# A change to a kernel

A Trainium2 kernel in raw Bass. Each change is traced through the code before it is run; then its result is given, and at the end why.

## The inputs

From the reference program:

~~~python
D_MODEL = 1024
BATCH = 1
SEQ = 256
DEPTH = 2
D_FF = 2816
MLA_HEADS = 4
MLA_Q_LORA = 384
MLA_KV_LORA = 256
MLA_NOPE = 128
MLA_ROPE = 64
MLA_V = 128
MLA_W = MLA_HEADS * MLA_V
MLSTM_HEADS = 4
MLSTM_DH = 128
MLSTM_W = MLSTM_HEADS * MLSTM_DH
MLSTM_CONV = 4
RET_HEADS = 4
RET_DH = 128
RET_W = RET_HEADS * RET_DH
N_BRANCH = 3
Q_BLOCK = 128
CHUNK = 128
ROPE_THETA = 10000.0
NORM_EPS = 1e-5
NEG_INF = -1e30
DN_ALPHA = (2 * DEPTH) ** 0.25
DN_BETA = (8 * DEPTH) ** -0.25
IN_SPLITS = (MLA_Q_LORA, MLA_KV_LORA, MLA_ROPE,
             MLSTM_W, MLSTM_W, MLSTM_W,
             MLSTM_HEADS, MLSTM_HEADS, MLSTM_W,
             RET_W, RET_W, RET_W, RET_W,
             N_BRANCH * D_MODEL)
IN_COLS = sum(IN_SPLITS)
kernel_name = 'hybrid_mla_mlstm_retention_macaron_deepnorm'
~~~

The reference program's inputs, by name, type and shape:

~~~text
x: float32 [1, 256, 1024]
positions: int32 [1, 256]
ffn1_w_gate: float32 [2, 1024, 2816]
ffn1_w_up: float32 [2, 1024, 2816]
ffn1_w_down: float32 [2, 2816, 1024]
ln1_g: float32 [2, 1024]
ln1_b: float32 [2, 1024]
w_in: float32 [2, 1024, 7880]
mla_q_norm_g: float32 [2, 384]
mla_w_uq: float32 [2, 384, 768]
mla_kv_norm_g: float32 [2, 256]
mla_w_ukv: float32 [2, 256, 1024]
mlstm_conv_w: float32 [2, 4, 1024]
mlstm_conv_b: float32 [2, 1024]
mlstm_gate_b: float32 [2, 8]
mlstm_norm_g: float32 [2, 512]
ret_norm_g: float32 [2, 512]
w_br_mla: float32 [2, 512, 1024]
w_br_mlstm: float32 [2, 512, 1024]
w_br_ret: float32 [2, 512, 1024]
gate_b: float32 [2, 3, 1024]
w_out: float32 [2, 1024, 1024]
ln2_g: float32 [2, 1024]
ln2_b: float32 [2, 1024]
ffn2_w_gate: float32 [2, 1024, 2816]
ffn2_w_up: float32 [2, 1024, 2816]
ffn2_w_down: float32 [2, 2816, 1024]
ln3_g: float32 [2, 1024]
ln3_b: float32 [2, 1024]
~~~

## The kernel

This version passes the check below. Parts that the changes do not touch are left out, as marked.

~~~python
from contextlib import ExitStack
import concourse.bass as bass
import numpy as np
from concourse import mybir
F32 = mybir.dt.float32
F32R = mybir.dt.float32r
I32 = mybir.dt.int32
ALU = mybir.AluOpType
ACT = mybir.ActivationFunctionType
AX = mybir.AxisListType
P = 128
DEPTH, SEQ, D_MODEL, D_FF = 2, 256, 1024, 2816
TT = SEQ // P
KC = D_MODEL // P
HEADS, DH = 4, 128
ROPE = 64
Q_LORA, KV_LORA = 384, 256
QC, VC = Q_LORA // P, KV_LORA // P
# ... lines 19 to 21 left out
MLA_SCALE = (DH + ROPE) ** -0.5
HEAD_SCALE = DH ** -0.5
# ... lines 24 to 27 left out
UNIT = 2048
RING = 5
# ... lines 30 to 37 left out
LINE = 64
C_MQ, C_MV, C_GATES, C_MO = 704, 1728, 2240, 2248
C_RQ, C_RK, C_RV, C_RG, C_GL = 2760, 3272, 3784, 4296, 4808
PARAM_SIZES = dict(ln_g=24, ln_b=24, q_g=QC, kv_g=VC, conv_w=CONV * 8, conv_b=8, ml_g=4, rt_g=4,
# ... lines 42 to 46 left out
CONST_SIZES = dict(ident=P, ones=P, mask=384, pmask=384, decay=HEADS * 384, sel=HEADS * P,
# ... lines 48 to 59 left out
def constants():
# ... lines 61 to 71 left out
    for h in range(HEADS):
# ... lines 73 to 78 left out
    for n, half in enumerate((DH // 2, ROPE // 2)):
# ... lines 80 to 85 left out
def build(nc, a):
    ctx = ExitStack()
    at = [nc.sbuf_base]
    def place(name, shape, dt, offset):
        return nc.alloc_sbuf_tensor_at(name, shape, dt, offset=offset)
    def sb(name, shape, dt=F32):
        nbytes = 4 * int(np.prod(shape[1:]))
        t = place(name, shape, dt, region(nbytes, LINE if nbytes >= 512 else 32))
        return t
    def region(nbytes, line=LINE):
        start = at[0] + line - 1 & -line
        at[0] = start + nbytes
        return start
    def sem(name):
        return ctx.enter_context(nc.semaphore(name))
    cst = sb("cst", [P, NCONST])
    par_all = sb("par_all", [P, DEPTH, NPAR])
    tables = sb("tables", [P, 4, SEQ])
    cos_r, sin_r, cos_m, sin_m = (tables[:, n, :] for n in range(4))
    r_raw = region(4 * RING * UNIT)
    raw, wlo = place("raw", [P, RING, UNIT], F32, r_raw), place("wlo", [P, RING, UNIT], F32R, r_raw)
    whi = sb("whi", [P, RING, UNIT], F32R)
# ... lines 108 to 113 stand in the diff
    rstd = sb("rstd", [P, TT])
    shift = sb("shift", [P, TT])
    mx = sb("mx", [P, HEADS, 2])
# ... lines 117 to 125 stand in the diff
    hhi = place("hhi", [P, 2 * SEQ], F32R, r_u2 + 4096)
    hlo = place("hlo", [P, 2 * SEQ], F32R, r_u2 + 6144)
    z = place("z", [P, TT, D_MODEL], F32, r_u2)
    hhi_last = place("hhi_last", [P, 2 * SEQ], F32R, r_u2 + 8192)
    hlo_last = place("hlo_last", [P, 2 * SEQ], F32R, r_u2 + 10240)
    gsum = place("gsum", [P, 2 * SEQ], F32, r_u2 + 12288)
    usum = place("usum", [P, 2 * SEQ], F32, r_u2 + 14336)
# ... lines 133 to 145 stand in the diff
    rows_all = place("rows_all", [P, 2 * SEQ], F32, r_rows + 3072)
    row_m = rows_all[0:HEADS, :]
    hst = place("hst", [P, 4, 4, 6], F32, r_rows)
    hmv = place("hmv", [P, 4, 4, 2], F32, r_rows + 384)
    hsd = place("hsd", [P, 4, 4], F32, r_rows + 512)
# ... lines 151 to 163 stand in the diff
    q_nope = place("q_nope", [P, HEADS, SEQ], F32, r_b + 1024)
# ... lines 165 to 171 stand in the diff
    ml_v = place("ml_v", [P, TT, HEADS, DH + 1], F32, r_mv)
    gate = place("gate", [P, 4, SEQ], F32, r_mv)
    rq = place("rq", [P, HEADS, SEQ], F32, r_rq)
    rk = place("rk", [P, HEADS, SEQ], F32, r_rk)
    pos_i = place("pos_i", [P, SEQ], I32, r_y)
    pos_f = place("pos_f", [P, SEQ], F32, r_y + 1024)
    ang = place("ang", [P, SEQ], F32, r_y + 2048)
    turns = place("turns", [P, SEQ], F32, r_y + 3072)
    whole = place("whole", [P, SEQ], F32, r_y + 4096)
    ps = ctx.enter_context(nc.psum_tensor("ps", [P, 8, 512], F32))
# ... lines 182 to 184 left out
    def par_col(l, name, n):
        o = PARAM_AT[name] + n
        return par_all[:, l, o:o + 1]
    ident, ones = C("ident"), C("ones")
    square_loaded, const_loaded = sem("square_loaded"), sem("const_loaded")
    x_loaded, out_stored = [sem(f"x_loaded{t}") for t in range(TT)], sem("out_stored")
    w_loaded = [sem(f"w_loaded{s}") for s in range(RING)]
    c2_loaded = sem("c2_loaded")
    w_hi, w_lo, w_used = sem("w_hi"), sem("w_lo"), sem("w_used")
# ... lines 194 to 213 left out
    rot_copied, rot_parts, rotated = sem("rot_copied"), sem("rot_parts"), sem("rotated")
# ... lines 215 to 217 left out
    mo_ready, rg_ready = sem("mo_ready"), sem("rg_ready")
    s_done, s_masked, s_max, s_negmax = sem("s_done"), sem("s_masked"), sem("s_max"), sem("s_negmax")
    s_exp, s_rsum, s_probs = sem("s_exp"), sem("s_rsum"), sem("s_probs")
    p_turned, p_copied, mla_done = sem("p_turned"), sem("p_copied"), sem("mla_done")
    f_pre, f_abs, f_exp, f_log = sem("f_pre"), sem("f_abs"), sem("f_exp"), sem("f_log")
    log_f, g_row_ready, a_row_ready, m_row_ready = sem("log_f"), sem("g_row"), sem("a_row"), sem("m_row")
    gm_row_ready, floor_ready, a_turned, a_copied = sem("gm_row"), sem("floor_row"), sem("a_turned"), sem("a_copied")
    bc_done, bc_copied, decay_arg, decay_ready = sem("bc_done"), sem("bc_copied"), sem("decay_arg"), sem("decay_ready")
    ml_scored, ml_probs, ml_summed = sem("ml_scored"), sem("ml_probs"), sem("ml_summed")
# ... lines 227 to 233 stand in the diff
    def done_no(n):
        return n + 1
    def load_no(n):
        own = [l * U_LAYER + MIX_BASE + 4 for l in range(DEPTH)]
        return n // RING + 1 - sum(c <= n and c % RING == n % RING for c in own)
    def w_low(n):
        return wlo[:, n % RING, 0:size_of(n)]
# ... lines 241 to 248 left out
    def tile_no(stage, t):
        return stage * TT + t + 1
    def half_no(stage, t, half):
        return (stage * TT + t) * 2 + half + 1
    MIX_SIZE = ([2048] * 4 + [KC * C2] + [2048] * 4 + [QC * 384] * 2 + [VC * 1024]
# ... lines 254 to 257 left out
    def flat(ap):
        return ap.rearrange("p a b -> p (a b)")
# ... lines 260 to 263 left out
    PROJ = ["c0", "c1", "c2", "qk0", "qk1", "qk2", "qk3", "qn0", "qr", "qn1", "kn0", "kn1", "v0", "v1",
            "rq0", "rq1", "rk0", "rk1", "rv0", "rv1", "mo0", "mo1", "rg0", "rg1"]
    SMALL = ["rms", "S0", "S1", "T0", "T1", "pv0", "S2", "S3", "pv1", "T2", "T3", "bc0"]
    BANK = {n: 4 + i % 4 for i, n in enumerate(PROJ)} | {n: i % 4 for i, n in enumerate(SMALL)}
# ... lines 268 to 274 left out
    def _(sp):
# ... lines 276 to 280 left out
        def load(n, src, shape):
            if n >= RING:
                sp.wait_ge(w_used, done_no(n - RING))
            sp.dma_start(raw[:, n % RING, 0:int(np.prod(shape))].rearrange("p (a b) -> p a b", a=shape[0]), src)\
              .then_inc(w_loaded[n % RING], 16)
        def chunks(src):
            return src.rearrange("(k p) n -> p k n", p=P)
        def load_in(l, m, lo, n):
            load(l * U_LAYER + MIX_BASE + m, chunks(a["w_in"][l, :, lo:lo + n]), (KC, n))
        def load_half(l, m, lo, half):
            rows = slice(half * D_MODEL // 2, (half + 1) * D_MODEL // 2)
            load(l * U_LAYER + MIX_BASE + m, chunks(a["w_in"][l, rows, lo:lo + 512]), (KC // 2, 512))
        def ffn(l, w):
            base = l * U_LAYER + FFN_BASE[w]
            wg, wu, wd = (a[f"ffn{w + 1}_w_{n}"] for n in ("gate", "up", "down"))
            def cols(src, f):
                return chunks(src[l, :, f * FB:(f + 1) * FB])
            def rows(f):
                return chunks(wd[l, f * FB:(f + 1) * FB, :])
            if l == w == 0:
                for n, src in enumerate((cols(wg, 0), cols(wu, 0))):
                    dst = raw[:, n, :].rearrange("p (a b) -> p a b", a=KC)
                    sp.dma_start(dst[:, 0:KC // 2, :], src[:, 0:KC // 2, :]).then_inc(half_loaded[n], 16)
                    sp.dma_start(dst[:, KC // 2:, :], src[:, KC // 2:, :]).then_inc(w_loaded[n], 16)
                    if n == 0:
                        load_x(1)
            else:
                load(base, cols(wg, 0), (KC, FB))
                load(base + 1, cols(wu, 0), (KC, FB))
            for j in range(1, NF):
                load(base + 3 * j - 1, cols(wg, j), (KC, FB))
                load(base + 3 * j, cols(wu, j), (KC, FB))
                load(base + 3 * j + 1, rows(j - 1), (2, D_MODEL))
            load(base + 3 * NF - 1, rows(NF - 1), (2, D_MODEL))
        def mixer(l):
# ... lines 316 to 322 left out
            dst = raw[:, n % RING, 0:KC * C2].rearrange("p (a b) -> p a b", a=KC)
            for c0, lo, width in ((0, 512, 192), (192, C_GATES, 32), (C2 - HEADS, C_GATES + HEADS, HEADS)):
                sp.dma_start(dst[:, :, c0:c0 + width], chunks(a["w_in"][l, :, lo:lo + width]))\
                  .then_inc(c2_loaded, 16)
            for i in range(4):
                load_in(l, 5 + i, C_MQ + 256 * i, 256)
            for i in range(2):
                load(m0 + 9 + i, chunks(a["mla_w_uq"][l, :, 384 * i:384 * i + 384]), (QC, 384))
# ... lines 331 to 337 stand in the diff
            for b in range(3):
                for h in range(2):
                    for i in range(2):
                        load_in(l, 22 + 6 * b + 3 * h + i, C_GL + b * D_MODEL + 512 * h + 256 * i, 256)
                    load(m0 + 24 + 6 * b + 3 * h, chunks(a["w_br"][l, b, :, 512 * h:512 * h + 512]), (HEADS, 512))
            for i in range(MIX_OUT):
# ... lines 344 to 349 left out
        for i, dst in enumerate((g_row, b_row)):
            sp.dma_start(dst[:, :], a["ln_rows"][DEPTH - 1, 2, i, :].partition_broadcast(P)).then_inc(rows_loaded, 16)
        for half in range(2 * TT):
            t, part = half // 2, slice(512 * (half % 2), 512 * (half % 2) + 512)
            sp.wait_ge(out_ready, half + 1)
            sp.dma_start(a["out"][0, t * P:(t + 1) * P, part], z[:, t, part]).then_inc(out_stored, 16)
        sp.wait_ge(out_stored, 2 * TT * 16)
    @block.gpsimd
    def _(pool):
# ... lines 359 to 365 left out
        for n in range(4):
# ... lines 367 to 369 left out
            pool.tensor_scalar(ang[:, :], pos_f[:, :], C("invf", 1, n // 2), None, ALU.mult).then_inc(angle_step, 1)
            pool.wait_ge(angle_step, s0 + 1)
            pool.tensor_scalar(turns[:, :], ang[:, :], 1 / TWO_PI, quarter, ALU.mult, ALU.add).then_inc(angle_step, 1)
# ... lines 373 to 375 left out
            pool.tensor_scalar(turns[:, :], turns[:, :], ROUND, None, ALU.subtract).then_inc(angle_step, 1)
            for i, part in enumerate((PI_A, PI_B, PI_C)):
                pool.wait_ge(angle_step, s0 + 4 + 2 * i)
                pool.tensor_scalar(whole[:, :], turns[:, :], part, None, ALU.mult).then_inc(angle_step, 1)
                pool.wait_ge(angle_step, s0 + 5 + 2 * i)
                pool.tensor_tensor(ang[:, :], ang[:, :], whole[:, :], ALU.subtract).then_inc(angle_step, 1)
# ... lines 382 to 386 left out
        for n in (1, 3):
            pool.tensor_scalar(tables[:, n, :], tables[:, n, :], C("sign", 1, n // 2), None,
                               ALU.mult).then_inc(sign_ready, 1)
    @block.scalar
    def _(act):
# ... lines 392 to 397 left out
        def ffn(l, w):
            base = l * U_LAYER + FFN_BASE[w]
            nth = nth_ffn(l, w)
            def tile_silu(t):
# ... lines 402 to 405 left out
                act.activation(silu[:, t * SEQ:(t + 1) * SEQ], ps[:, TILE_BANK[t], 0:SEQ], ACT.Silu).then_inc(tok_silu, 1)
# ... lines 407 to 411 left out
            def silu_of(j):
# ... lines 413 to 417 left out
                act.activation(silu[:, :], gsum[:, :], ACT.Silu).then_inc(silu_done, 1)
# ... lines 419 to 437 left out
        def scale_x(stage, t):
            act.wait_ge(rows_turned, half_no(stage, t, 1))
            tok = slice(t * P, (t + 1) * P)
            for k in range(4, KC):
                src = ps[:, 5, (k - 4) * P:(k - 3) * P]
                if stage == 0:
                    last = act.activation(xf[:, k, tok], src, ACT.Copy)
                else:
                    l, w = (stage - 1) // 3, (stage - 1) % 3
                    last = act.activation(xf[:, k, tok], src, ACT.Identity, bias=par_col(l, "ln_b", 8 * w + k),
                                          scale=par_col(l, "ln_g", 8 * w + k))
            last.then_inc(x_upper, 1)
        def layer_norm(l, w):
            turn = l * 3 + w
            act.activation(warm[:, :], C("eps", 1), ACT.Sqrt)
            for t in range(TT):
# ... lines 454 to 462 left out
        def mixer(l):
            m0 = l * U_LAYER + MIX_BASE
            def copy(dst, job, lo=0, n=512, func=ACT.Copy, src=slice(0, P)):
                return act.activation(dst, ps[src, BANK[job], lo:lo + n], func)
            def swap(job, half):
                copy(rot[:, :], job)
                for p0 in range(0, P, half):
                    p1 = p0 ^ half
                    last = copy(rot_sw[p0:p0 + half, :], job, src=slice(p1, p1 + half))
# ... lines 472 to 478 left out
            def pt_copy(h):
                act.wait_ge(p_turned, l * 4 + (h + 1))
                copy(pt[:, h % 2, :], f"T{h}", 0, 384).then_inc(p_copied, 1)
            def bc_copy(p):
                act.wait_ge(bc_done, l * 2 + (p + 1))
                copy(flat(bc[:, 2 * p:2 * p + 2, :]), f"bc{p}").then_inc(bc_copied, 1)
# ... lines 485 to 490 stand in the diff
                               bias=C("eps", 1)).then_inc(h_std, 1)
            hi(m0 + 2)
            hi(m0 + 3)
            if l == 0:
                act.wait_ge(sign_ready, 2)
                act.activation(tables[:, :, :], tables[:, :, :], ACT.Sin).then_inc(sin_ready, 1)
# ... lines 497 to 499 left out
            copy(flat(lat[:, 0:2, :]), "c0").then_inc(lat_copied, 1)
            hi(m0 + 6)
            act.wait_ge(w_used, done_no(m0 + 3))
            copy(flat(lat[:, 2:4, :]), "c1").then_inc(lat_copied, 1)
            hi(m0 + 7)
            act.wait_ge(w_used, done_no(m0 + 4))
            copy(lat[:, 4, :], "c2", 0, SEQ).then_inc(lat_copied, 1)
            for p0 in (0, ROPE):
                copy(rot[p0:p0 + ROPE, 0:SEQ], "c2", SEQ, SEQ, src=slice(0, ROPE))
            for i in range(4):
                p0, p1 = 32 * i, 32 * (1 - i % 2)
                last = copy(rot_sw[p0:p0 + 32, 0:SEQ], "c2", SEQ, SEQ, src=slice(p1, p1 + 32))
            last.then_inc(rot_copied, 1)
            act.activation(row_i[:, :], ps[ROPE:ROPE + HEADS, BANK["c2"], SEQ:], ACT.Identity,
                           bias=par_col(l, "i_b", 0)[ROPE:ROPE + HEADS, :])
            act.activation(row_f[:, :], ps[96:96 + HEADS, BANK["c2"], SEQ:], ACT.Identity,
                           bias=par_col(l, "f_b", 0)[96:96 + HEADS, :]).then_inc(f_pre, 1)
# ... lines 517 to 527 left out
            copy(flat(q_nope[:, 0:2, :]), "qn0").then_inc(q_copied, 1)
            act.wait_ge(w_used, done_no(m0 + 10))
            act.wait_ge(rotated, l * 6 + 1)
            swap("qr", 32).then_inc(rot_copied, 1)
            copy(flat(q_nope[:, 2:4, :]), "qn1").then_inc(q_copied, 1)
            hi(m0 + 13)
            act.wait_ge(k_done, l + 1)
            copy(flat(k_nope[:, 0:2, :]), "kn0").then_inc(k_copied, 1)
            copy(flat(k_nope[:, 2:4, :]), "kn1").then_inc(k_copied, 1)
            hi(m0 + 14)
            act.wait_ge(conv_tap, l * 32 + 16)
            act.activation(ml_qk[:, 0:4, :], ml_qk[:, 0:4, :], ACT.Silu).then_inc(qk_silu, 1)
# ... lines 540 to 545 left out
            act.activation(row_t[:, :], row_t[:, :], ACT.Ln, bias=C("one")[0:HEADS, :]).then_inc(f_log, 1)
            act.wait_ge(conv_tap, l * 32 + 32)
            act.activation(ml_qk[:, 4:8, :], ml_qk[:, 4:8, :], ACT.Silu).then_inc(qk_silu, 1)
# ... lines 549 to 555 left out
            swap("rq0", 64).then_inc(rot_copied, 1)
# ... lines 557 to 561 left out
            swap("rq1", 64).then_inc(rot_copied, 1)
# ... lines 563 to 569 left out
            swap("rk0", 64).then_inc(rot_copied, 1)
            decay(0)
            decay(1)
            hi(m0 + 19)
            act.wait_ge(w_used, done_no(m0 + 15))
            act.wait_ge(rotated, l * 6 + 5)
            swap("rk1", 64).then_inc(rot_copied, 1)
            hi(m0 + 20)
            bc_copy(1)
            hi(m0 + 21)
# ... lines 580 to 597 stand in the diff
                for h in range(2):
                    for i in range(3):
                        hi(m0 + 26 + 6 * b + 3 * h + i)
                        if i == 2:
                            continue
                        act.wait_ge(w_used, done_no(m0 + 22 + 6 * b + 3 * h + i))
                        act.wait_ge(branch_added, turn * 4 + (2 + i if h else 1))
                        if b == h == 0:
                            act.wait_ge(ml_summed, l * 4 + 4)
                        for c in range(2):
                            last = act.activation(gate[:, 2 * i + c, :], ps[:, GATE_BANK[i], c * SEQ:(c + 1) * SEQ],
                                                  ACT.Sigmoid, bias=par_col(l, "gate_b", KC * b + 4 * h + 2 * i + c))
# ... lines 610 to 612 left out
        def hi_half(n, half):
            part = slice(half * UNIT // 2, (half + 1) * UNIT // 2)
            act.wait_ge(w_loaded[n] if half else half_loaded[n], 16)
            act.activation(whi[:, n, part], raw[:, n, part], ACT.Copy).then_inc(w_hi if half else half_hi, 1)
# ... lines 617 to 634 left out
    def _(dve):
        def lo(n):
            dve.wait_ge(w_hi, done_no(n))
            dve.tensor_tensor(w_low(n), raw[:, n % RING, 0:size_of(n)], whi[:, n % RING, 0:size_of(n)].bitcast(F32),
                              ALU.subtract).then_inc(w_lo, 1)
        def ffn(l, w):
            base = l * U_LAYER + FFN_BASE[w]
            nth = nth_ffn(l, w)
            def tile_product(t):
# ... lines 644 to 648 left out
                part = slice(t * SEQ, (t + 1) * SEQ)
                dve.scalar_tensor_tensor(out=hid[:, part], in0=ps[:, TILE_BANK[t] + 1, 0:SEQ], scalar=0.5 / ALPHA,
                                         in1=silu[:, part], op0=ALU.mult, op1=ALU.mult).then_inc(tok_hid, 1)
            def tile_split():
# ... lines 653 to 655 left out
                dve.tensor_tensor(hlo[:, :], ps[:, FFN_UP + 1, :], hhi[:, :].bitcast(F32), ALU.subtract).then_inc(hid_lo, 1)
# ... lines 657 to 660 left out
            def product(j):
# ... lines 662 to 672 left out
                dve.scalar_tensor_tensor(out=hid[:, :], in0=up, scalar=0.5 / ALPHA, in1=silu[:, :],
                                         op0=ALU.mult, op1=ALU.mult).then_inc(prod_done, 1)
            def split(j):
# ... lines 676 to 681 left out
                dve.tensor_tensor(dst_lo[:, :], hid[:, :], dst_hi[:, :].bitcast(F32),
                                  ALU.subtract).then_inc(hid_lo, 1)
# ... lines 684 to 700 left out
        def split_x(stage, t, half):
            part, tok = slice(4 * half, 4 * half + 4), slice(t * P, (t + 1) * P)
            dve.tensor_copy(xhi[:, part, tok], xf[:, part, tok]).then_inc(x_hi, 1)
            dve.wait_ge(x_hi, half_no(stage, t, half))
            dve.tensor_tensor(xlo[:, part, tok], xf[:, part, tok], xhi[:, part, tok].bitcast(F32),
                              ALU.subtract).then_inc(x_ready, 1)
        def scale_x(stage, t):
            dve.wait_ge(rows_turned, half_no(stage, t, 0))
            tok = slice(t * P, (t + 1) * P)
            if stage == 0:
                last = dve.tensor_copy(xf[:, 0:4, tok], ps[:, 4, :].rearrange("p (k n) -> p k n", k=4))
            else:
                l, w = (stage - 1) // 3, (stage - 1) % 3
                for k in range(4):
                    last = dve.tensor_scalar(xf[:, k, tok], ps[:, 4, k * P:(k + 1) * P], par_col(l, "ln_g", 8 * w + k),
                                             par_col(l, "ln_b", 8 * w + k), ALU.mult, ALU.add)
# ... lines 717 to 719 left out
        def layer_norm(l, w):
# ... lines 721 to 728 left out
            def aggregate(t):
                dve.wait_ge(ln_stats, turn * 4 + (2 * t + 2))
                dve.bn_aggr(mv[:, t, :], flat(stats[:, t, :, :])).then_inc(ln_var, 1)
# ... lines 732 to 735 left out
            def store_rows(t):
                dve.wait_ge(rows_loaded, 32)
                dve.wait_ge(ln_var, tile_no(turn, t))
                for c in range(2):
                    if c:
                        invert(t)
                    part = slice(512 * c, 512 * c + 512)
                    dve.scalar_tensor_tensor(out=z[:, t, part], in0=ps[:, 2 * t + c, :], scalar=mv[:, t, 0:1],
                                             in1=g_row[:, part], op0=ALU.subtract, op1=ALU.mult).then_inc(rows_scaled, 1)
                for c in range(2):
                    part = slice(512 * c, 512 * c + 512)
                    dve.wait_ge(rows_scaled, 2 * t + c + 1)
                    dve.scalar_tensor_tensor(out=z[:, t, part], in0=z[:, t, part], scalar=rstd[:, t:t + 1],
                                             in1=b_row[:, part], op0=ALU.mult, op1=ALU.add).then_inc(out_ready, 1)
            def normalise(t):
                dve.scalar_tensor_tensor(out=shift[:, t:t + 1], in0=mv[:, t, 0:1], scalar=-1.0, in1=rstd[:, t:t + 1],
                                         op0=ALU.mult, op1=ALU.mult).then_inc(ln_shift, 1)
                dve.tensor_scalar(z[:, t, 0:512], ps[:, 2 * t, :], mv[:, t, 0:1], rstd[:, t:t + 1],
                                  ALU.subtract, ALU.mult).then_inc(rows_lo, 1)
# ... lines 755 to 777 left out
        def mixer(l):
            m0 = l * U_LAYER + MIX_BASE
            def stt(out, in0, scalar, op0, in1, op1):
                return dve.scalar_tensor_tensor(out=out, in0=in0, scalar=scalar, in1=in1, op0=op0, op1=op1)
            def rotate(r, dst, cos, sin, n=2):
# ... lines 783 to 786 left out
                dve.wait_ge(rot_copied, l * 6 + (r + 1))
                dve.tensor_tensor(wide(rot), wide(rot), factors[0], ALU.mult)
                dve.tensor_tensor(wide(rot_sw), wide(rot_sw), factors[1], ALU.mult).then_inc(rot_parts, 1)
                dve.wait_ge(rot_parts, l * 6 + (r + 1))
                if dst is None:
                    for i in range(2):
                        r_h = slice(ROPE * i, ROPE * i + ROPE)
                        last = dve.tensor_tensor(q_rope[r_h, i::2, :], wide(rot)[r_h], wide(rot_sw)[r_h], ALU.add)
                    last.then_inc(rotated, 1)
                else:
                    dve.tensor_tensor(dst, wide(rot), wide(rot_sw), ALU.add).then_inc(rotated, 1)
            def conv(i):
                dve.wait_ge(conv_copied, l * 4 + (i + 1))
                dve.wait_ge(conv_pad, l + 1)
                for n, tap in enumerate(range(CONV - 1, -1, -1)):
                    for c, j in enumerate((2 * i, 2 * i + 1)):
                        col = par_col(l, "conv_w", 8 * tap + j)
                        shifted = conv_in[:, j, tap:tap + SEQ]
                        if n == 0:
                            dve.tensor_scalar(ml_qk[:, j, :], shifted, col, par_col(l, "conv_b", j),
                                              ALU.mult, ALU.add).then_inc(conv_tap, 1)
                        else:
                            dve.wait_ge(conv_tap, l * 32 + (8 * i + 2 * (n - 1) + c + 1))
                            stt(ml_qk[:, j, :], shifted, col, ALU.mult, ml_qk[:, j, :], ALU.add).then_inc(conv_tap, 1)
            def scores(h):
# ... lines 812 to 814 left out
                stt(sc[:, h % 2, :], ps[:, BANK[f"S{h}"], 0:384], MLA_SCALE, ALU.mult, C("mask"),
# ... lines 816 to 821 left out
                dve.tensor_scalar(mx[:, h, :], mx[:, h, :], -1.0, None, ALU.mult).then_inc(s_negmax, 1)
            def probs(h):
# ... lines 824 to 826 left out
                for q, (c0, c1) in enumerate(((0, P), (P, 3 * P))):
                    last = dve.tensor_scalar(sc[:, h % 2, c0:c1], sc[:, h % 2, c0:c1], rinv[:, h, q:q + 1],
                                             None, ALU.mult)
                last.then_inc(s_probs, 1)
            def split_y(n, src):
                hi_p, lo_p = (flat(t[:, n // 2, 2 * (n % 2):2 * (n % 2) + 2, :]) for t in (yhi, ylo))
                dve.tensor_copy(hi_p, src).then_inc(y_hi, 1)
                dve.wait_ge(y_hi, l * 6 + (n + 1))
                dve.tensor_tensor(lo_p, src, hi_p.bitcast(F32), ALU.subtract).then_inc(y_lo, 1)
            def y_mla(p):
                dve.wait_ge(mla_done, l * 2 + (p + 1))
                split_y(p, ps[:, BANK[f"pv{p}"], :])
            def args(h):
# ... lines 840 to 845 left out
                stt(sc[:, h % 2, 0:SEQ], bc[:, h, :], a_col[:, 0, 0, h:h + 1], ALU.subtract,
                    C("pmask", SEQ), ALU.add)
                stt(sc[:, h % 2, SEQ:384], bc[:, h, P:SEQ], a_col[:, 0, 1, h:h + 1], ALU.subtract,
                    C("pmask", P, SEQ), ALU.add).then_inc(decay_arg, 1)
            def weigh(h):
                dve.wait_ge(ml_scored, l * 4 + (h + 1))
                dve.wait_ge(decay_ready, l * 4 + (h + 1))
                stt(sc[:, h % 2, :], ps[:, BANK[f"mS{h}"], 0:384], HEAD_SCALE, ALU.mult, sc[:, h % 2, :],
                    ALU.mult).then_inc(ml_probs, 1)
            def ml_scale(n):
                for i in range(2):
                    den = ps[:, BANK[f"mpv{2 * n + i}"], DH::SEQ]
                    dve.wait_ge(ml_summed, l * 4 + (2 * n + i + 1))
                    stt(hq[:, n, i, :], den, -1.0, ALU.mult, a_col[:, 1, :, 2 * n + i], ALU.max).then_inc(den_step, 1)
                for i in range(2):
                    den = ps[:, BANK[f"mpv{2 * n + i}"], DH::SEQ]
# ... lines 862 to 866 left out
                for i in range(2):
                    num = halves(ps[:, BANK[f"mpv{2 * n + i}"], :])[:, :, 0:DH]
                    dve.tensor_tensor(halves(hn[:, n, i * SEQ:(i + 1) * SEQ]), num,
                                      hq[:, n, i, :].unsqueeze(2).broadcast_to([P, TT, DH]), ALU.mult)\
                       .then_inc(h_scaled, 1)
            def head_rows(n, k):
                return hn[:, n, k * DH:(k + 1) * DH] if n < 2 else ps[:, BANK[f"rpv{n - 2}"], k * DH:(k + 1) * DH]
# ... lines 874 to 883 left out
                last.then_inc(h_var, 1)
            def head_invert(g):
                dve.wait_ge(h_std, l * 2 + (g + 1))
                dve.reciprocal(hsd[:, 2 * g:2 * g + 2, :], hsd[:, 2 * g:2 * g + 2, :]).then_inc(h_rstd, 1)
            def head_norm(n):
                dve.wait_ge(h_rstd, l * 2 + (n // 2 + 1))
# ... lines 890 to 909 stand in the diff
                    dve.wait_ge(rt_summed, l * 2 + 1)
                stt(pt[:, h % 2, :], ps[:, BANK[f"rS{h}"], 0:384], HEAD_SCALE, ALU.mult,
                    C("decay", 384, 384 * h), ALU.mult).then_inc(rt_probs, 1)
            dve.memset(conv_in[:, :, 0:CONV - 1], 0.0).then_inc(conv_pad, 1)
            for i in range(2):
                dve.memset(q_rope[ROPE * i:ROPE * i + ROPE, 1 - i::2, :], 0.0)
# ... lines 916 to 918 left out
            dve.memset(ml_v[:, :, :, DH:], 1.0).then_inc(ones_set, 1)
            dve.wait_ge(w_used, done_no(m0 + 1))
            for t in range(TT):
                dve.tensor_copy(ml_v[:, t, :, 0:DH], ps[:, BANK[f"mv{t}"], :].rearrange("p (h d) -> p h d", h=HEADS))\
                   .then_inc(v_copied, 1)
            lo(m0 + 5)
            for i in range(3):
                part = slice(2 * i, min(2 * i + 2, QC + VC))
                dve.wait_ge(lat_copied, l * 3 + (i + 1))
                dve.tensor_tensor(lat_sq[:, part, :], lat[:, part, :], lat[:, part, :],
                                  ALU.mult).then_inc(lat_squared, 1)
# ... lines 930 to 939 left out
            for c in range(QC + VC):
                g = par_col(l, "q_g", c) if c < QC else par_col(l, "kv_g", c - QC)
                last = stt(lat[:, c, :], lat[:, c, :], g, ALU.mult,
                           lat_rs[:, 0:SEQ] if c < QC else lat_rs[:, SEQ:], ALU.mult)
            last.then_inc(lat_scaled, 1)
            dve.wait_ge(lat_scaled, l + 1)
            dve.tensor_copy(lhi[:, :, :], lat[:, :, :]).then_inc(lat_hi, 1)
            dve.wait_ge(lat_hi, l + 1)
            dve.tensor_tensor(llo[:, :, :], lat[:, :, :], lhi[:, :, :].bitcast(F32), ALU.subtract).then_inc(lat_lo, 1)
# ... lines 949 to 958 left out
            for t in range(TT):
# ... lines 960 to 963 left out
            stt(row_t[:, :], row_f[:, :], -1.0, ALU.mult, row_f[:, :], ALU.max).then_inc(f_abs, 1)
# ... lines 965 to 971 left out
            stt(row_f[:, :], row_f[:, :], 0.0, ALU.min, row_t[:, :], ALU.subtract).then_inc(log_f, 1)
# ... lines 973 to 976 left out
            dve.tensor_tensor(row_i[:, :], row_i[:, :], row_t[:, :], ALU.subtract).then_inc(a_row_ready, 1)
# ... lines 978 to 991 left out
            dve.tensor_copy(a_col[:, :, :, :].rearrange("p c t h -> p (c t h)"),
                            ps[:, BANK["aT"], 0:2 * TT * HEADS]).then_inc(a_copied, 1)
# ... lines 994 to 1011 left out
            for t in range(TT):
# ... lines 1013 to 1029 left out
            for b in range(3):
                turn = l * 3 + b
                for h in range(2):
                    lo(m0 + 26 + 6 * b + 3 * h)
                    if b == h == 0:
                        head_invert(1)
                        head_norm(2)
# ... lines 1037 to 1044 stand in the diff
                        part = gate[:, 2 * c:2 * c + 2, :]
                        dst = merged[:, 4 * h + 2 * c:4 * h + 2 * c + 2, :]
                        if b == 0:
                            stt(dst, halves(ps[:, BRANCH_BANK[c], :]), 1.0 / ALPHA, ALU.mult, part, ALU.mult)\
                                .then_inc(branch_added, 1)
                        else:
                            stt(part, halves(ps[:, BRANCH_BANK[c], :]), 1.0 / ALPHA, ALU.mult, part, ALU.mult)\
                                .then_inc(gate_used, 1)
                    for c in range(2):
                        if b:
                            dst = merged[:, 4 * h + 2 * c:4 * h + 2 * c + 2, :]
                            dve.wait_ge(gate_used, l * 8 + (4 * b + 2 * h + c - 3))
                            dve.wait_ge(branch_added, turn * 4 + (2 * h + c - 2))
                            dve.tensor_tensor(dst, dst, gate[:, 2 * c:2 * c + 2, :], ALU.add).then_inc(branch_added, 1)
                    if b == 2:
                        for i in (2 * h, 2 * h + 1):
                            part = slice(2 * i, 2 * i + 2)
                            dve.wait_ge(branch_added, turn * 4 + (i + 2))
                            dve.tensor_copy(mhi[:, part, :], merged[:, part, :]).then_inc(m_hi, 1)
                            dve.wait_ge(m_hi, l * 4 + (i + 1))
                            dve.tensor_tensor(mlo[:, part, :], merged[:, part, :], mhi[:, part, :].bitcast(F32),
                                              ALU.subtract).then_inc(m_lo, 1)
# ... lines 1067 to 1069 left out
        def lo_half(n, half):
            part = slice(half * UNIT // 2, (half + 1) * UNIT // 2)
# ... lines 1072 to 1075 left out
            dve.tensor_tensor(w_low(n)[:, part], raw[:, n, part], whi[:, n, part].bitcast(F32),
                              ALU.subtract).then_inc(w_lo if half else half_lo, 1)
# ... lines 1078 to 1098 left out
    def _(pe):
# ... lines 1100 to 1105 left out
        def turn_rows(stage, t):
# ... lines 1107 to 1112 left out
            for k in range(KC):
# ... lines 1114 to 1137 left out
        def two_chunks(bank, n, width=256, n_k=KC, xh=x_h, xl=x_l):
            for c in range(2):
                last = features(ps[:, bank, c * SEQ:(c + 1) * SEQ], n, width, slice(c * P, (c + 1) * P), xh, xl, n_k)
            return last
        def tile_columns(out, n, kk, x_kk, t, start, stop):
            wh, wl = slot(n, out.shape[1])
            tok = slice(t * P, (t + 1) * P)
# ... lines 1145 to 1150 left out
        def paired(bank, n):
            wh, wl = slot(n, FB)
            cols = slice((bank % 2) * P, (bank % 2 + 1) * P)
            for kk in range(KC):
                if kk:
                    pe.matmul(ps[:, bank, 0:SEQ], wl[:, kk, cols], xhi[:, kk, :], start=False, stop=False)
                last = pe.matmul(ps[:, bank, :], wh[:, kk, cols], xpair[:, kk, :, :],
                                 start=kk == 0, stop=kk == KC - 1)
# ... lines 1159 to 1161 left out
        def tokens(k, bank, kk, t_hi, t_lo, start, stop):
            wh, wl = slot(k, D_MODEL)
            cols = slice(512 * (bank % 2), 512 * (bank % 2) + 512)
# ... lines 1165 to 1168 left out
        def chunks_of(t_hi, t_lo):
            def pick(kk, t):
                part = slice(kk * SEQ + t * P, kk * SEQ + (t + 1) * P)
                return t_hi[:, part], t_lo[:, part]
# ... lines 1173 to 1278 left out
        def mixer(l):
            m0 = l * U_LAYER + MIX_BASE
            stage = l * 3 + 1
            def project(m, job):
                pe.wait_ge(w_lo, done_no(m0 + m))
                two_chunks(BANK[job], m0 + m).then_inc(w_used, 1)
            def values_half(m, jobs, half):
                pe.wait_ge(w_lo, done_no(m0 + m))
                for t, job in enumerate(jobs):
                    for kk in range(KC // 2):
                        last = tile_columns(ps[:, BANK[job], :], m0 + m, kk, half * KC // 2 + kk, t,
                                            half == kk == 0, half == 1 and kk == KC // 2 - 1)
                last.then_inc(w_used, 1)
# ... lines 1292 to 1300 left out
            def mla_turn(h):
                pe.wait_ge(s_probs, l * 4 + (h + 1))
                for src in range(3):
                    last = pe.transpose(ps[:, BANK[f"T{h}"], src * P:(src + 1) * P],
                                        sc[:, h % 2, src * P:(src + 1) * P], ident)
                last.then_inc(p_turned, 1)
            def values(out, v, h, probs):
                cols = slice(h * DH, (h + 1) * DH)
# ... lines 1309 to 1319 left out
            def ret_values(p):
                for i in range(2):
                    pe.wait_ge(rt_probs, l * 4 + (2 * p + i + 1))
                    outs = [ps[:, BANK[f"rpv{p}"], (2 * i + t) * DH:(2 * i + t + 1) * DH] for t in range(TT)]
                    cols = slice((2 * p + i) * DH, (2 * p + i + 1) * DH)
                    last = token_values(outs, pt[:, i, :], [rv[:, t, cols] for t in range(TT)])
                last.then_inc(rt_summed, 1)
            def key_scores(job, q, k, h):
                out = ps[:, BANK[job], :]
# ... lines 1329 to 1334 left out
            def ml_values(h):
                outs = [ps[:, BANK[f"mpv{h}"], t * SEQ:t * SEQ + DH + 1] for t in range(TT)]
                pe.wait_ge(ml_probs, l * 4 + (h + 1))
                token_values(outs, sc[:, h % 2, :], [ml_v[:, t, h, :] for t in range(TT)]).then_inc(ml_summed, 1)
# ... lines 1339 to 1344 left out
            def head_turn(n):
                pe.wait_ge(h_ready, l * 4 + (n + 1))
                for k in range(4):
                    last = pe.transpose(ps[:, BANK[f"hT{n}"], k * P:(k + 1) * P], hn[:, n, k * DH:(k + 1) * DH], ident)
                last.then_inc(h_turned, 1)
# ... lines 1350 to 1364 left out
            project(2, "c0")
            project(3, "c1")
            pe.wait_ge(w_lo, done_no(m0 + 4))
            pe.wait_ge(v_copied, l * 6 + 1)
            features(ps[:, BANK["c2"], 0:SEQ], m0 + 4, C2, slice(0, P), x_h, x_l, KC)
            last = features(ps[0:C2 - P, BANK["c2"], SEQ:], m0 + 4, C2, slice(P, C2), x_h, x_l, KC)
            last.then_inc(w_used, 1)
            pe.wait_ge(v_copied, l * 6 + 2)
            project(5, "qk0")
            pe.wait_ge(lat_added, l * 3 + 3)
            pe.matmul(ps[:, BANK["rms"], 0:SEQ], ones, lat_sq[:, 0, :], start=True, stop=True)
            pe.matmul(ps[:, BANK["rms"], SEQ:], ones, lat_sq[:, QC, :], start=True, stop=True).then_inc(lat_summed, 1)
            pe.wait_ge(lat_copied, l * 3 + 1)
            project(6, "qk1")
            pe.wait_ge(lat_copied, l * 3 + 2)
            project(7, "qk2")
            pe.wait_ge(f_pre, l + 1)
            project(8, "qk3")
            pe.wait_ge(lat_lo, l + 1)
            q_h, q_l = latent(0)
            for i in range(2):
# ... lines 1386 to 1391 left out
                two_chunks(BANK[f"qn{i}"], k, 384, QC, q_h, q_l)
                features(ps[:, BANK["qr"], i * SEQ:(i + 1) * SEQ], k, 384, slice(2 * P, 3 * P), q_h, q_l, QC)\
                    .then_inc(w_used, 1)
            k = m0 + 11
            k_h, k_l = latent(QC)
            pe.wait_ge(w_lo, done_no(k))
            for i in range(2):
# ... lines 1399 to 1402 left out
                for c in range(2):
                    last = features(ps[:, BANK[f"kn{i}"], c * SEQ:(c + 1) * SEQ], k, 1024,
                                    slice(256 * (2 * i + c), 256 * (2 * i + c) + P), k_h, k_l, VC)
            last.then_inc(k_done, 1)
            wv = [t.rearrange("p k (h n) -> p k h n", n=256) for t in slot(k, 1024)]
            for t in range(TT):
                if t == 0:
                    pe.wait_ge(rot_copied, l * 6 + 2)
                else:
                    pe.wait_ge(q_copied, l * 2 + 2)
                tok = slice(t * P, (t + 1) * P)
                for kk in range(VC):
                    last = tile3(ps[:, BANK[f"v{t}"], :], lhi[:, QC + kk, tok], llo[:, QC + kk, tok],
                                 wv[0][:, kk, :, P:256], wv[1][:, kk, :, P:256], kk == 0, kk == VC - 1)
# ... lines 1417 to 1421 left out
            project(12, "rq0")
# ... lines 1423 to 1426 left out
            project(13, "rq1")
# ... lines 1428 to 1434 left out
            project(14, "rk0")
            pe.wait_ge(y_lo, l * 6 + 1)
# ... lines 1437 to 1439 left out
            for c, rows in enumerate((row_i, row_m[:, SEQ:])):
                for t in range(TT):
                    pos = (c * TT + t) * HEADS
                    last = pe.matmul(ps[:, BANK["aT"], pos:pos + HEADS], rows[:, t * P:(t + 1) * P],
                                     ident[0:HEADS, 0:HEADS], start=True, stop=True)
# ... lines 1445 to 1450 left out
            project(15, "rk1")
# ... lines 1452 to 1458 left out
            pe.wait_ge(rot_copied, l * 6 + 4)
            values_half(16, ("rv0", "rv1"), 0)
            pe.wait_ge(ones_set, l + 1)
            pe.wait_ge(bc_copied, l * 2 + 1)
            ml_values(0)
            pe.wait_ge(y_lo, l * 6 + 2)
            ml_values(1)
            spread(1)
            values_half(17, ("rv0", "rv1"), 1)
# ... lines 1468 to 1475 stand in the diff
            ml_values(3)
# ... lines 1477 to 1493 stand in the diff
                    for i in range(2):
                        k = m0 + 22 + 6 * b + 3 * h + i
                        pe.wait_ge(w_lo, done_no(k))
                        pe.wait_ge(gates_ready, turn * 4 + (2 + i if h else 1))
                        if b == h == 0:
                            pe.wait_ge(mo_ready, l * 2 + i + 1)
# ... lines 1500 to 1509 left out
                    else:
                        pe.wait_ge(branch_added, turn * 4 + 1)
                        pe.wait_ge(rg_ready, l * 2 + 2)
                        pe.wait_ge(y_lo, l * 6 + (2 * b + 2))
                    for c in range(4):
                        last = features(ps[:, BRANCH_BANK[c // 2], (c % 2) * SEQ:(c % 2 + 1) * SEQ], k, 512,
                                        slice(c * P, (c + 1) * P), lambda kk: yhi[:, b, kk, :],
                                        lambda kk: ylo[:, b, kk, :], HEADS)
                    last.then_inc(w_used, 1)
            def merged_chunks(i):
                def pick(kk, t):
                    return mhi[:, 2 * i + kk, t * P:(t + 1) * P], mlo[:, 2 * i + kk, t * P:(t + 1) * P]
                return pick
            for i in range(MIX_OUT):
# ... lines 1524 to 1526 left out
                if i == 0:
                    for t in range(TT):
# ... lines 1529 to 1544 left out
def lay_out(inputs):
# ... lines 1546 to 1549 left out
    uq = np.asarray(inputs["mla_w_uq"]).reshape(DEPTH, Q_LORA, 2, 2, DH + ROPE)
    a["mla_w_uq"] = np.concatenate([uq[..., :DH].reshape(DEPTH, Q_LORA, 2, 2 * DH),
                                    uq[..., DH:].reshape(DEPTH, Q_LORA, 2, 2 * ROPE)], axis=3)\
# ... lines 1553 to 1557 left out
    def rows_as_column(v, row):
        out = np.zeros((DEPTH, P, 1), np.float32)
        out[:, row:row + HEADS, 0] = v
        return out
    gate_b = np.asarray(inputs["mlstm_gate_b"])
    parts = dict(
# ... lines 1564 to 1568 left out
        ml_g=columns(inputs["mlstm_norm_g"]), rt_g=columns(inputs["ret_norm_g"]),
        gate_b=columns(np.asarray(inputs["gate_b"]).reshape(DEPTH, -1)),
        i_b=rows_as_column(gate_b[:, :HEADS], ROPE), f_b=rows_as_column(gate_b[:, HEADS:], 96))
# ... lines 1572 to 1586 left out
~~~

## The check

Each version is built for the chip and then run in the instruction-level simulator with its race detector on. The run must end, and the outputs must be finite and agree with the reference within bounds. A version can fail by a data race, a semaphore race, a deadlock, NaN or inf, wrong values, a read of memory that it has not written, or a refusal by the build. The simulator fills memory that was never written with NaN and refuses most reads of bytes that still belong to an earlier tile.

## Change 1, to the kernel above

~~~diff
--- before.py
+++ after.py
@@ -108,6 +108,8 @@
     xpair = sb("xpair", [P, KC, 2, SEQ], F32R)
     xhi, xlo = xpair[:, :, 0, :], xpair[:, :, 1, :]
     xf = sb("xf", [P, KC, SEQ])
+    r_rows, r_y, r_b, r_qk, r_rq, r_rk = (region(n) for n in (5120, 24576 + LINE, 15360, 8192, 4096, 4096))
+    r_u2, r_mv = region(22656), region(4 * TT * HEADS * (DH + 1))
     stats = sb("stats", [P, TT, 2, 6])
     mv = sb("mv", [P, TT, 2])
     std = sb("std", [P, TT])
@@ -117,9 +119,7 @@
     rowsum = sb("rowsum", [P, HEADS, 2])
     rinv = sb("rinv", [P, HEADS, 2])
     a_col = sb("a_col", [P, 2, TT, HEADS])
-    pause, warm = sb("pause", [P, 1]), sb("warm", [P, 1])
-    r_u2, r_rows, r_y, r_b = region(22656), region(5120), region(24576), region(15360)
-    r_qk, r_mv, r_rq, r_rk = region(8192), region(4 * TT * HEADS * (DH + 1)), region(4096), region(4096)
+    warm = sb("warm", [P, 1])
     assert at[0] <= nc.sbuf_top, (at[0], nc.sbuf_top)
     silu = place("silu", [P, 2 * SEQ], F32, r_u2)
     hid = place("hid", [P, 2 * SEQ], F32, r_u2 + 2048)
@@ -133,13 +133,12 @@
     PADW = SEQ + CONV - 1
     conv_in = place("conv_in", [P, 8, PADW], F32, r_u2)
     rv = place("rv", [P, TT, HEADS * DH], F32, r_u2)
-    rg = place("rg", [P, HEADS, SEQ], F32, r_u2 + 4096)
+    rg = place("rg", [P, HEADS, TT, DH], F32, r_u2 + 4096)
     rot = place("rot", [P, 2 * SEQ], F32, r_u2 + 8320)
     rot_sw = place("rot_sw", [P, 2 * SEQ], F32, r_u2 + 10368)
     bc = place("bc", [P, HEADS, SEQ], F32, r_u2 + 12416)
     sc = place("sc", [P, 2, 384], F32, r_u2 + 16512)
     pt = place("pt", [P, 2, 384], F32, r_u2 + 19584)
-    hy = place("hy", [P, 2, 2 * SEQ], F32, r_u2 + 16512)
     row_i = place("row_i", [HEADS, SEQ], F32, r_rows)
     row_f = place("row_f", [HEADS, SEQ], F32, r_rows + 1024)
     row_t = place("row_t", [HEADS, SEQ], F32, r_rows + 2048)
@@ -151,13 +150,13 @@
     hq = place("hq", [P, 2, 2, TT], F32, r_rows + 576)
     lat = place("lat", [P, QC + VC, SEQ], F32, r_y)
     lat_sq = place("lat_sq", [P, QC + VC, SEQ], F32, r_y + 5120)
-    lhi = place("lhi", [P, QC + VC, SEQ], F32R, r_y + 10240)
-    llo = place("llo", [P, QC + VC, SEQ], F32R, r_y + 15360)
-    yhi = place("yhi", [P, 3, HEADS, SEQ], F32R, r_y)
-    ylo = place("ylo", [P, 3, HEADS, SEQ], F32R, r_y + 12288)
+    lhi = place("lhi", [P, QC + VC, SEQ], F32R, r_y + LINE + 10240)
+    llo = place("llo", [P, QC + VC, SEQ], F32R, r_y + LINE + 15360)
+    yhi = place("yhi", [P, 3, HEADS, SEQ], F32R, r_y + LINE)
+    ylo = place("ylo", [P, 3, HEADS, SEQ], F32R, r_y + LINE + 12288)
     mhi = place("mhi", [P, KC, SEQ], F32R, r_y)
-    mlo = place("mlo", [P, KC, SEQ], F32R, r_y + 12288)
-    q_rope = place("q_rope", [P, HEADS, SEQ], F32, r_y + 20480)
+    mlo = place("mlo", [P, KC, SEQ], F32R, r_y + LINE + 12288)
+    q_rope = place("q_rope", [P, HEADS, SEQ], F32, r_y + LINE + 20480)
     g_row = place("g_row", [P, D_MODEL], F32, r_y)
     b_row = place("b_row", [P, D_MODEL], F32, r_y + 4096)
     k_rope = place("k_rope", [P, SEQ], F32, r_b)
@@ -165,7 +164,7 @@
     k_nope = place("k_nope", [P, HEADS, SEQ], F32, r_b + 7168)
     v_mla = place("v_mla", [P, TT, HEADS * DH], F32, r_b + 11264)
     hn = place("hn", [P, 4, 2 * SEQ], F32, r_b)
-    mo = place("mo", [P, HEADS, SEQ], F32, r_b + 8192)
+    mo = place("mo", [P, HEADS, TT, DH], F32, r_b + 8192)
     lat_rs = place("lat_rs", [P, 2 * SEQ], F32, r_b + 13312)
     ml_qk = place("ml_qk", [P, 8, SEQ], F32, r_qk)
     merged = place("merged", [P, KC, SEQ], F32, r_qk)
@@ -227,7 +226,7 @@
     ones_set, den_step, den_inv, h_scaled = sem("ones_set"), sem("den_step"), sem("den_inv"), sem("h_scaled")
     rt_scored, rt_probs, rt_summed = sem("rt_scored"), sem("rt_probs"), sem("rt_summed")
     h_stats, h_var, h_std, h_rstd = sem("h_stats"), sem("h_var"), sem("h_std"), sem("h_rstd")
-    h_ready, h_turned, h_gated = sem("h_ready"), sem("h_turned"), sem("h_gated")
+    h_normed, h_ready, h_turned = sem("h_normed"), sem("h_ready"), sem("h_turned")
     y_hi, y_lo = sem("y_hi"), sem("y_lo")
     gates_ready, gate_used = sem("gates_ready"), sem("gate_used")
     branch_added, m_hi, m_lo = sem("branch_added"), sem("m_hi"), sem("m_lo")
@@ -331,7 +330,7 @@
             load(m0 + 11, chunks(a["mla_w_ukv"][l, :, :]), (VC, 1024))
             for m, c in ((12, C_RQ), (14, C_RK), (16, C_RV), (18, C_MO), (20, C_RG)):
                 for i in range(2):
-                    if c == C_RV:
+                    if c in (C_RV, C_MO, C_RG):
                         load_half(l, m + i, c, i)
                     else:
                         load_in(l, m + i, c + 256 * i, 256)
@@ -485,6 +484,8 @@
             def decay(h):
                 act.wait_ge(decay_arg, l * 4 + (h + 1))
                 act.activation(sc[:, h % 2, :], sc[:, h % 2, :], ACT.Exp, scale=-1.0).then_inc(decay_ready, 1)
+            def gates(dst, t, job, func):
+                return act.activation(dst[:, :, t, :], ps[:, BANK[job], :].rearrange("p (h d) -> p h d", h=HEADS), func)
             def head_std(g):
                 act.wait_ge(h_var, l * 4 + (2 * g + 2))
                 act.activation(hsd[:, 2 * g:2 * g + 2, :], hmv[:, 2 * g:2 * g + 2, :, 1], ACT.Sqrt,
@@ -580,18 +581,16 @@
             decay(2)
             decay(3)
             hi(m0 + 22)
-            act.wait_ge(w_used, done_no(m0 + 18))
-            copy(flat(mo[:, 0:2, :]), "mo0", func=ACT.Sigmoid).then_inc(mo_ready, 1)
             hi(m0 + 23)
             act.wait_ge(w_used, done_no(m0 + 19))
-            copy(flat(mo[:, 2:4, :]), "mo1", func=ACT.Sigmoid).then_inc(mo_ready, 1)
+            for t in range(TT):
+                gates(mo, t, f"mo{t}", ACT.Sigmoid).then_inc(mo_ready, 1)
             head_std(0)
             hi(m0 + 24)
-            act.wait_ge(w_used, done_no(m0 + 20))
-            copy(flat(rg[:, 0:2, :]), "rg0", func=ACT.Silu).then_inc(rg_ready, 1)
             hi(m0 + 25)
             act.wait_ge(w_used, done_no(m0 + 21))
-            copy(flat(rg[:, 2:4, :]), "rg1", func=ACT.Silu).then_inc(rg_ready, 1)
+            for t in range(TT):
+                gates(rg, t, f"rg{t}", ACT.Silu).then_inc(rg_ready, 1)
             head_std(1)
             for b in range(3):
                 turn = l * 3 + b
@@ -890,20 +889,25 @@
                 for k in range(4):
                     last = dve.tensor_scalar(hn[:, n, k * DH:(k + 1) * DH], head_rows(n, k), hmv[:, n, k, 0:1],
                                              hsd[:, n, k:k + 1], ALU.subtract, ALU.mult)
-                last.then_inc(h_ready, 1)
-            def gate_out(n):
-                p = n % 2
+                last.then_inc(h_normed, 1)
+                dve.wait_ge(mo_ready if n < 2 else rg_ready, l * 2 + 2)
+                dve.wait_ge(h_normed, l * 4 + (n + 1))
+                gates = (mo if n < 2 else rg)[:, 2 * (n % 2):2 * (n % 2) + 2, :, :].rearrange("p h t d -> p (h t d)")
+                dve.tensor_tensor(hn[:, n, :], hn[:, n, :], gates, ALU.mult).then_inc(h_ready, 1)
+            def gain_out(n):
                 dve.wait_ge(h_turned, l * 4 + (n + 1))
-                dve.wait_ge(mo_ready if n < 2 else rg_ready, l * 2 + (p + 1))
-                if n >= 2:
-                    dve.wait_ge(y_lo, l * 6 + (n + 1))
                 for i in range(2):
-                    part = slice(i * SEQ, (i + 1) * SEQ)
-                    last = stt(hy[:, p, part], ps[:, BANK[f"hT{n}"], part], par_col(l, "ml_g" if n < 2 else "rt_g", 2 * p + i),
-                               ALU.mult, (mo if n < 2 else rg)[:, 2 * p + i, :], ALU.mult)
-                last.then_inc(h_gated, 1)
-                dve.wait_ge(h_gated, l * 4 + (n + 1))
-                split_y(n + 2, hy[:, p, :])
+                    hd = 2 * (n % 2) + i
+                    src, g = ps[:, BANK[f"hT{n}"], i * SEQ:(i + 1) * SEQ], par_col(l, "ml_g" if n < 2 else "rt_g", hd)
+                    last = dve.tensor_scalar(yhi[:, 1 + n // 2, hd, :], src, g, None, ALU.mult)
+                last.then_inc(y_hi, 1)
+                dve.wait_ge(y_hi, l * 6 + (n + 3))
+                for i in range(2):
+                    hd = 2 * (n % 2) + i
+                    src, g = ps[:, BANK[f"hT{n}"], i * SEQ:(i + 1) * SEQ], par_col(l, "ml_g" if n < 2 else "rt_g", hd)
+                    last = stt(ylo[:, 1 + n // 2, hd, :], src, g, ALU.mult, yhi[:, 1 + n // 2, hd, :].bitcast(F32),
+                               ALU.subtract)
+                last.then_inc(y_lo, 1)
             def ret_probs(h):
                 dve.wait_ge(rt_scored, l * 4 + (h + 1))
                 if h >= 2:
@@ -1037,8 +1041,8 @@
                         head_norm(3)
                     lo(m0 + 27 + 6 * b + 3 * h)
                     if b == 0:
-                        gate_out(2 * h)
-                        gate_out(2 * h + 1)
+                        gain_out(2 * h)
+                        gain_out(2 * h + 1)
                     dve.wait_ge(w_used, done_no(m0 + 24 + 6 * b + 3 * h))
                     dve.wait_ge(gates_ready, turn * 4 + (2 * h + 3))
                     for c in range(2):
@@ -1468,8 +1472,8 @@
             ml_scores(2)
             pe.wait_ge(bc_copied, l * 2 + 2)
             ml_scores(3)
-            pe.wait_ge(rot_copied, l * 6 + 5)
-            project(18, "mo0")
+            pe.wait_ge(rot_copied, l * 6 + 6)
+            values_half(18, ("mo0", "mo1"), 0)
             pe.wait_ge(h_scaled, l * 4 + 1)
             ml_values(2)
             pe.wait_ge(h_scaled, l * 4 + 2)
@@ -1477,17 +1481,16 @@
             pe.wait_ge(rotated, l * 6 + 6)
             ret_scores(0)
             ret_scores(1)
-            pe.wait_ge(rot_copied, l * 6 + 6)
-            project(19, "mo1")
+            values_half(19, ("mo0", "mo1"), 1)
             pe.wait_ge(h_scaled, l * 4 + 3)
             pe.wait_ge(v_copied, l * 6 + 6)
             ret_values(0)
             ret_scores(2)
             ret_scores(3)
-            project(20, "rg0")
+            values_half(20, ("rg0", "rg1"), 0)
             pe.wait_ge(h_scaled, l * 4 + 4)
             ret_values(1)
-            project(21, "rg1")
+            values_half(21, ("rg0", "rg1"), 1)
             for b in range(3):
                 turn = l * 3 + b
                 for h in range(2):
~~~

### Trace

1. Hunks in order.
 - Regions: `r_rows, r_y, r_b, r_qk, r_rq, r_rk`, then `r_u2, r_mv`, move ahead of `stats`. `r_y` grows by `LINE`; `pause` goes.
 - `rg` and `mo` become `[P, HEADS, TT, DH]`; `hy` goes.
 - `lhi`, `llo`, `yhi`, `ylo`, `mlo`, `q_rope` shift by 64 bytes; `mhi` stays at `r_y`.
 - Semaphore `h_gated` goes and `h_normed` comes.
 - Loads 18 to 21 use `load_half`.
 - ACT: new `gates`; `mo` and `rg` are written per token tile, with the waits on weights 18 and 20 removed.
 - DVE: `head_norm` multiplies by the gate; `gain_out` replaces `gate_out`.
 - PE: `values_half` replaces `project` for 18 to 21, and the `rot_copied` wait moves.

2. Space. Constant sizes are partly hidden, but the start S after `xf` is the same in both versions and 64-aligned, so the ends compare exactly. Old: small tensors 96 + 7·32 + 64 + 32 + 4 = 420, rounded to 448. Then come 22656 + 5120 + 24576 + 15360 + 8192 + 4160 (4128 padded) + 4096 + 4096 = 88256, ending at S+88704. New: 5120 + 24640 + 15360 + 8192 + 4096 + 4096 = 61504, plus 22656 gives 84160, plus 4128 gives 88288, which is 32-aligned. Adding 96 + 224 + 64 + 4 ends at S+88676. The new layout is 28 bytes shorter, so `assert at[0] <= nc.sbuf_top` holds.

3. Aliases inside `r_y`. `yhi` covers 64 to 12352 and `ylo` 12352 to 24640, exactly the region's end. Branch 2 of `yhi` starts at 8256. Does `mhi`, 0 to 8192, written during b = 2, touch it? No; it covers only branches 0 and 1. `mlo` is 12352 to 20544, and branch 2 of `ylo` begins at 20544. `lat_sq` ends at 10240 and `lhi` begins at 10304; `llo` ends at 20544, where `q_rope` begins. The shifted tensors keep their mutual offsets, and `mhi` keeps its old overlap with `lat` and `g_row`.

4. Weight layout. `load_half` brings rows 512·half onward, 512 columns, shape (4, 512) = 2048 elements, the same as (8, 256). `values_half` uses `x_kk = half * KC // 2 + kk`: 0..3, then 4..7. `start` is true only at `half == kk == 0`, `stop` at half 1, kk 3. The output is tokens on partitions and head·128+d on columns, for tile t in bank `mo{t}` or `rg{t}`.

5. Banks. `PROJ` places `rk0`, `rk1`, `rv0`, `rv1`, `mo0`, `mo1`, `rg0`, `rg1` at 4, 5, 6, 7, 4, 5, 6, 7. Load 18 now writes 4 and 5 together. Has `rk1` been read out? The wait is `rot_copied, l * 6 + 6`, and the increments are c2, qr, rq0, rq1, rk0, rk1, so 6 is the `rk1` swap. Load 20 writes 6 and 7; `v_copied, l * 6 + 6` stands ahead of `ret_values(0)`, so both `rv` copies are over.

6. Could another job sit in bank 5 or 7 while the accumulation is open? The lines that place `mS`, `mpv`, `rS`, `rpv` are left out. The printed waits fit pairs reused among banks 0 to 3: `h_scaled` 1 and 2 around `ml_values(2)` and `(3)`, 3 and 4 ahead of the `ret_values`. Before the change bank 5 held live `rk1` and then `mo1` across these jobs. For bank 7, `rS2` and `rS3` alone are not excluded by the old order. Nothing printed places them there. A `start` matmul clears bits over its own bank, as the Trainium skill's PSUM page states, so other banks do not disturb the open group.

7. Does the earlier wait for `rot_copied` 6 deadlock? PE has just waited `bc_copied, l * 2 + 2`, and ACT issues `bc_copy(1)` after `swap("rk1", 64)`. ACT is strict FIFO by the Trainium skill's TensorE page, so the swap is already ahead. The wait adds no new dependence.

8. ACT. `hi(m0 + 23)` needs load 23, which needs use of 18; PE reaches that without `mo_ready`. Then `w_used` of 19 implies 18, because PE matmuls complete in program order. `gates(mo, 0)` reads bank 4 and `gates(mo, 1)` bank 5. PE's later `mo_ready, l * 2 + i + 1` keeps its meaning: count 1 frees bank 4, count 2 frees bank 5. `rg_ready` likewise covers 6, then 7.

9. Does DVE wait in a cycle in `head_norm`? For n < 2 it waits `mo_ready` 2. Yet it first waits `h_rstd`, from `head_invert(0)`, which waits `h_std` from `head_std(0)`, and ACT issues that after both `mo` gates. For n ≥ 2, `head_std(1)` follows both `rg` gates in the same manner. The new wait is met by work that the older one already demanded.

10. Index match. `hn[:, n, :]` is column i·256 + t·128 + d: `ml_scale` uses i·SEQ with halves, and `ret_values` uses `(2 * i + t) * DH`. The gate slice for heads 2(n%2), 2(n%2)+1, flattened as `p (h t d)`, gives the same column order. Row p is token t·128+p in both. For n = 3 the heads are 2 and 3. The in-place product waits `h_normed, l * 4 + n + 1`, incremented once per n in order; `h_ready` then covers the product for PE's transposes.

11. `gain_out`. For n = 0 the target is `yhi[:, 1, 0:2]`, and for n = 3 it is `yhi[:, 2, 2:4]`, as `split_y(2)` and `split_y(5)` had it. `y_hi` was 2 after the MLA pair, so n = 0 waits 3 and n = 3 waits 6. Each instruction reads one PSUM tensor; `stt` takes hT as in0 and SBUF `yhi` as in1, computing hT·g − hi. `y_lo` rises after the second read of hT, so a release on it remains sound. Its total is 6 per layer, matching PE's `2 * b + 2`.

12. Removed names. The wait on `y_lo` guarded `hy`, which no longer exists. `mo` and `rg` keep 4096 bytes at the same offsets within their regions, are written no earlier than before, and are last read earlier. No printed line left after the change uses `pause`, `hy` or `h_gated`.

13. Weighing. No fault is certain on a schedule. The riskiest access is `values_half(18)` writing bank 5 while `rk1` might be unread; `pe.wait_ge(rot_copied, l * 6 + 6)` closes it. Some doubt remains over the hidden bank table for bank 7. The forecast is that the version passes.

Verdict before the run: it passes the check (chance of passing: 87 in 100).

### Result

The version passed the check.

## Why change 1 passed

A near version failed with a data race:

~~~text
RaceCondition: Single-core race (core 0)
READ(yhi_96) without proper synchronization with prior op WRITE(mlo_99) which is DVE instruction #399, but this READ is only synchronized with DVE instructions through #395.
Prior Instruction I-2685 : DVE TensorTensor wait:S[m_hi]>=1 out=[dt.float32r@mlo_99_set:[[2048, 128], [1, 512]]] in=[dt.float32@merged_111_set:[[2048, 128], [1, 512]], dt.float32@mhi_98_set:[[2048, 128], [1, 512]]] op=AluOpType.subtract  update:S[m_lo]++1
[cut]
~~~

From that version to this one:

~~~diff
--- before.py
+++ after.py
@@ -156,5 +156,5 @@
     ylo = place("ylo", [P, 3, HEADS, SEQ], F32R, r_y + LINE + 12288)
     mhi = place("mhi", [P, KC, SEQ], F32R, r_y)
-    mlo = place("mlo", [P, KC, SEQ], F32R, r_y + 12288)
+    mlo = place("mlo", [P, KC, SEQ], F32R, r_y + LINE + 12288)
     q_rope = place("q_rope", [P, HEADS, SEQ], F32, r_y + LINE + 20480)
     g_row = place("g_row", [P, D_MODEL], F32, r_y)
~~~

The easiest break is in `r_y`. `yhi` spans bytes 64 to 12352; branch 2 takes 8256 to 12352. The line that keeps it right is `mlo = place("mlo", [P, KC, SEQ], F32R, r_y + LINE + 12288)`: `mlo` starts at 12352, where `yhi` stops, and ends at 20544, where branch 2 of `ylo` starts. `mhi`, 0 to 8192, stops short of branch 2.

The near version left `mlo` at `r_y + 12288`, so its first 64 bytes were the last 16 columns of head 3 in branch 2 of `yhi`. At `b == 2`, `h == 0` DVE waits for the first `w_br` half, then writes `mlo[:, 0:2, :]`. PE still reads `yhi[:, 2, 3, :]` for `h == 1`, and no printed wait orders that write with it.

The message fits: the write I-2685 to `mlo_99` of 512 elements waits `m_hi>=1`, the first `mlo` split, and the read is of `yhi_96`. The reading instruction is cut; it is likely the branch 2 matmul for `h == 1`.

The deciding rule, that a write to bytes a later reader still needs must be ordered with it, is the message's; the offsets come from the code. In the kernel before the change `mlo` and `yhi` both lacked `LINE`, so `yhi` ended exactly at 12288.

On a chip. No chip run of this version is shown, and a pass in the simulator leaves that open.

The trace in hindsight. The forecast was right. Step 3 decided it: "`yhi` covers 64 to 12352" and "`mlo` is 12352 to 20544" recount correctly and leave no shared byte, though the step compares `mlo` only with `ylo`, and step 13 named bank 5 as riskiest instead.

Step 6 is false in "bank 5 held live `rk1` and then `mo1` across these jobs": `swap("rk1", 64)` precedes `bc_copy(1)` on ACT, and PE waits `bc_copied, l * 2 + 2` before `ml_scores(3)`, so `rk1` was already read out by then and bank 5 was free until `mo1`.

Step 6 also rested on left-out bank lines; the pass settles the bank 7 doubt for the simulator only.

To carry over. When a change shifts some tensors of a shared byte region by a small pad, recompute start and end of every tensor there, and check each against neighbours of other names that are still read, down to the last bytes.
